# A change to a kernel

A Trainium2 kernel in raw Bass. Each change is traced through the code before it is run; then its result is given, and at the end why.

## The inputs

From the reference program:

~~~python
D_MODEL = 1024
BATCH = 1
SEQ = 512
DEPTH = 2
LRU_WIDTH = D_MODEL
LRU_BLOCKS = 8
LRU_BLOCK_W = LRU_WIDTH // LRU_BLOCKS
CONV_W = 4
LRU_C = 8.0
MLA_HEADS = 8
QK_NOPE = 128
QK_ROPE = 64
QK_HEAD = QK_NOPE + QK_ROPE
V_HEAD = D_MODEL // MLA_HEADS
Q_RANK = 256
KV_RANK = 128
ROPE_THETA = 10000.0
Q_BLOCK = 128
D_FF = -(-8 * D_MODEL // (3 * 256)) * 256
EPS = 1e-6
D_IN = LRU_WIDTH + Q_RANK + KV_RANK + QK_ROPE + 2 * D_MODEL
IN_SPLIT_POINTS = (LRU_WIDTH,
                   LRU_WIDTH + Q_RANK,
                   LRU_WIDTH + Q_RANK + KV_RANK,
                   LRU_WIDTH + Q_RANK + KV_RANK + QK_ROPE,
                   LRU_WIDTH + Q_RANK + KV_RANK + QK_ROPE + D_MODEL)
DEPTH_2 = 1
D_MIX = D_MODEL
MLSTM_WIDTH = D_MIX // 2
MLSTM_HEADS = 4
MLSTM_HEAD_DIM = MLSTM_WIDTH // MLSTM_HEADS
MLSTM_CHUNK = 64
CONV_WIDTH = 4
POOL_WIDTH = D_MIX - MLSTM_WIDTH
POOL_WINDOWS = (2, 4, 8, 16)
POOL_GROUPS = len(POOL_WINDOWS)
N_EXPERTS = 32
TOP_K = 4
def setup_inputs(seed=0):
    out = dict(first_inputs(seed))
    for name, value in second_inputs(seed + 1).items():
        if name != "x":
            out[name + "_2"] = value
    return out
def setup_inputs(seed=0):
    import zlib
    import numpy as np
    out = dict(_drawn_inputs(seed))
    spreads = {}
    factors = {'lru_ba': 8.0,
     'lru_bx': 4.388,
     'q_norm_g': 8.0,
     'kv_norm_g': 5.631,
     'ig_b_2': 64.0,
     'b_gate_2': 8.0,
     'b_up_2': 24.771,
     'b_down_2': 8.0,
     'head_norm_g_2': 2.855}
    for name, (base, spread) in spreads.items():
        noise = np.random.default_rng([zlib.crc32(name.encode()), seed]).standard_normal(out[name].shape)
        drawn = base * np.exp(spread * noise) if base else spread * noise
        out[name] = __import__('jax').numpy.asarray(drawn.astype(out[name].dtype))
    for name, factor in factors.items():
        out[name] = (out[name] * factor).astype(out[name].dtype)
    return out
~~~

## The kernel

This version passes the check below. Parts that the changes do not touch are left out, as marked.

~~~python
from contextlib import ExitStack
import numpy as np
import concourse.bass as bass
from concourse import mybir
F32 = mybir.dt.float32
F32R = mybir.dt.float32r
BF16 = mybir.dt.bfloat16
I32 = mybir.dt.int32
U32 = mybir.dt.uint32
ACT = mybir.ActivationFunctionType
ALU = mybir.AluOpType
AX = mybir.AxisListType
P = 128
D = 1024
S = 512
KD = D // P
# ... lines 17 to 19 left out
NOPE, ROPE = 128, 64
QR, KVR = 256, 128
DFF = 2816
NF = DFF // P // 2
# ... lines 24 to 28 left out
KB = 1024
# ... lines 30 to 40 left out
RAW_SLOTS, W_SLOTS = 4, 3
SLOT = 2048
class Signals:
    def __init__(self, nc, ctx, names, at):
        self.sem = {n: ctx.enter_context(nc.semaphore(n)) for n in names.split()}
        self.count = {n: 0 for n in self.sem}
        self.at, self.known = at, dict(at)
    def inc(self, name, number=None, also=(), n=1):
        self.count[name] += n
        for key in [(name, number), *also]:
            self.at[key] = (name, self.count[name])
        return self.sem[name], n
    def event(self, name, number=None):
        sem, value = self.known[name, number] if self.known else (next(iter(self.sem)), 1)
        return self.sem[sem], value
# ... lines 56 to 65 left out
    for half in range(2):
# ... lines 67 to 76 left out
    for kind, i, _ in W_CHUNKS:
# ... lines 78 to 83 left out
def split3(pe, out, lhi, llo, rhi, rlo, start, stop):
    pe.matmul(out, lhi, rhi, start=start, stop=False)
    pe.matmul(out, lhi, rlo, start=False, stop=False)
    return pe.matmul(out, llo, rhi, start=False, stop=stop)
# ... lines 88 to 108 left out
def layer_loads(sp, l, sg, m, W):
# ... lines 110 to 118 left out
    for n, (kind, i, _) in enumerate(CHUNKS):
# ... lines 120 to 122 left out
        raw = m["RAW"][:, slot, :]
# ... lines 124 to 126 left out
        elif kind in ("lru", "q", "ga", "gb"):
# ... lines 128 to 148 left out
        else:
            half, j = divmod(i, KD)
# ... lines 151 to 160 left out
def layer_act(act, sg, m, b, chunks=None):
# ... lines 162 to 213 left out
    for n, (kind, i, _) in enumerate(W_CHUNKS):
# ... lines 215 to 295 left out
    for q in range(2 * NF):
        half, j = divmod(q, NF)
# ... lines 298 to 308 left out
def layer_dve(v, sg, m, b):
# ... lines 310 to 312 left out
    def ada():
# ... lines 314 to 317 left out
        acc, raw = m["acc"][:, i % 2, :], m["RAW"][:, c % RAW_SLOTS, :]
# ... lines 319 to 415 left out
    for n, (kind, i, _) in enumerate(W_CHUNKS):
# ... lines 417 to 487 left out
            v.scalar_tensor_tensor(m["to"][:], m["tgb"][:, h, :], 1.0, b[7][:], ALU.add, ALU.mult).then_inc(*sg.inc("step_dve"))
# ... lines 489 to 502 left out
    def residual(kind, i, count, gain, also=()):
# ... lines 504 to 513 left out
    for q in range(2 * NF):
        half, j = divmod(q, NF)
# ... lines 516 to 534 left out
def layer_pe(pe, sg, m, b):
# ... lines 536 to 595 left out
    for kind, i in (("ga", 2), ("ga", 3), ("gb", 0), ("gb", 1), ("gb", 2), ("gb", 3)):
# ... lines 597 to 603 left out
        ins = split3(pe, out[:], m["ckvh"][:, tok], m["ckvl"][:, tok], ukv_hi[:, c:c + 512], ukv_lo[:, c:c + 512], True, True)
# ... lines 605 to 608 left out
    for h in range(-2, HEADS):
# ... lines 610 to 622 left out
        if h + 2 < HEADS:
# ... lines 624 to 640 left out
            ins.then_inc(*sg.inc("pe_step", also=[("kn_acc", a), *([("w_used", W_INDEX["uq", 0])] if a == 3 else []), *([("w_used", W_INDEX["uq", 1]), ("w_used", W_INDEX["ukv", 0])] if a == 7 else [])]))
# ... lines 642 to 670 left out
    for half in range(2):
        for j in range(NF):
            dense("fi", half * NF + j)
        for j in range(KD):
# ... lines 675 to 678 left out
            pe.wait_ge(*sg.event("ffl", half * NF + NF - 1))
# ... lines 680 to 682 left out
            ins.then_inc(*sg.inc("pe_step", also=[("acc", g), ("w_used", n)]))
START_SIGNALS = """st_x st_k st_c st_pos st_dve st_xt st_ev st_sin"""
def start_program(engine, who, sg, m, b, W):
# ... lines 686 to 692 left out
    if who == "dve":
# ... lines 694 to 714 left out
        v.tensor_scalar(k, a, float(np.pi), -2 * float(np.pi), ALU.is_gt, ALU.mult).then_inc(*sg.inc("st_dve"))
# ... lines 716 to 738 left out
def tensors(nc, ctx):
    m = {}
    def at(name, kib, shape, dtype=F32):
        m[name] = nc.alloc_sbuf_tensor_at(name, [shape[0], *shape[1:]], dtype, offset=BASE + int(kib * KB))
# ... lines 743 to 782 left out
    at("posi", 160, [P, S], I32)
# ... lines 784 to 791 left out
    up = lambda size: (size + 31) // 32 * 32
    o = up(int(202.125 * KB) + K_KEPT * 4)
    mix_tensors(at, o)
    moe_tensors(at)
    for name, n, dt in (("vec", NVEC, F32), ("mod", 48, F32), ("acc", 512, F32), ("idb", P, BF16), ("maskb", P, BF16),
# ... lines 797 to 799 left out
        at(name, o / KB, shape, dt)
        o += up(n * (2 if dt == BF16 else 4))
    assert BASE + o <= 229368, o
    return m
BASE = 16512
def program(nc, W, at, phases=("layers", "mix", "moe")):
    with ExitStack() as ctx:
        m = tensors(nc, ctx)
        b = [ctx.enter_context(nc.psum_tensor(f"bank{i}", [P, 512], F32)) for i in range(8)]
        start = Signals(nc, ctx, START_SIGNALS, at.setdefault("start", {}))
        layer = Signals(nc, ctx, LAYER_SIGNALS, at.setdefault("layer", {}))
        mix = Signals(nc, ctx, MIX_SIGNALS, at.setdefault("mix", {}))
        route = Signals(nc, ctx, ROUTE_SIGNALS, at.setdefault("route", {}))
# ... lines 813 to 819 stand in the diff
        done = ctx.enter_context(nc.semaphore("written"))
        after_mix = (DEPTH if layers else 0) + 2
        block = ctx.enter_context(nc.Block())
        def phase_end(eng, n):
            eng.drain().then_inc(arrived, 1)
            eng.wait_ge(go, n)
        def gather(sp):
            sp.wait_ge(arrived, 4)
            sp.sem_clear(arrived)
            sp.nop().then_inc(go, 1)
        def blocks(eng, who):
            eng.wait_ge(*route.event("bei"))
            return eng.value_load(m["bei"][0:1, NB:NB + 1], min_val=1, max_val=MAXB)
        def zero_results(pool, first, count):
            with pool.Fori(0, count) as i:
                rows = W["ybuf"][bass.ds((first + i) * P, P), :].rearrange("p (n d) -> p n d", d=P)
                zero = m["zero"][:].rearrange("p (o d) -> p o d", o=1).broadcast_to([P, KD, P])
                pool.dma_start(rows, zero).then_inc(zeroed, 16)
        def phases_of(eng, who, layer_part, moe_part):
            if who != "pool":
                start_program(eng, who, start, m, b, W)
            else:
                eng.memset(m["zero"][:], 0.0)
            phase_end(eng, 1)
            if layers:
                with eng.Fori(0, DEPTH) as l:
# ... lines 846 to 852 stand in the diff
            phase_end(eng, after_mix)
            if experts:
                route_program(eng, who, route, m, b, W, moe)
                moe_part(eng, blocks(eng, who))
                phase_end(eng, after_mix + 1)
                final_program(eng, who, final, m, W, moe)
        @block.sync
        def _(sp):
            start_program(sp, "sp", start, m, b, W)
            gather(sp)
            if layers:
                with sp.Fori(0, DEPTH) as l:
# ... lines 865 to 869 left out
                    sp.nop().then_inc(go, 1)
# ... lines 871 to 894 left out
def constants():
# ... lines 896 to 901 left out
    half = ROPE // 2
# ... lines 903 to 921 left out
    for at, name in ((V2_FIN, "final_norm_g"), (V2_N1, "norm1_g_2"), (V2_CW, "conv_w_2"), (V2_HN, "head_norm_g_2"),
                     (V2_PS, "pool_scale_2"), (V2_N2, "norm2_g_2")):
# ... lines 924 to 934 left out
EXPERTS, TOP = 32, 4
EPS_COL = K_E5
MAXB = S * TOP // P + EXPERTS
MIN_BLOCKS = S * TOP // P
# ... lines 939 to 954 left out
def mix_program(engine, who, sg, m, b, W):
# ... lines 956 to 959 left out
    if who == "sp":
        sp = engine
# ... lines 962 to 966 left out
        for n, (kind, i) in enumerate(MIX_CHUNKS):
# ... lines 968 to 974 left out
            sp.dma_start(m["RAW"][:, n % RAW_SLOTS, :].rearrange("p (k n) -> p k n", k=KD), src).then_inc(*sg.inc(f"mix_raw{n % RAW_SLOTS}", also=[("raw", n)], n=16))
        return
    if who == "act":
        act = engine
        fed = [0]
        def feed(upto):
            while fed[0] <= min(upto, CC - 1):
                n = fed[0]
                act.wait_ge(*sg.event("raw", n))
                if n >= W_SLOTS:
                    act.wait_ge(*sg.event("w_used", n - W_SLOTS))
                act.activation(m["WHI"][:, n % W_SLOTS, :], m["RAW"][:, n % RAW_SLOTS, :], ACT.Copy).then_inc(*sg.inc("mix_hi", n))
                fed[0] += 1
        for t in range(2):
# ... lines 989 to 996 left out
            act.activation(m["rstd"][:], b[4][:], ACT.Sqrt, bias=K[:, e:e + 1], scale=1.0 / D).then_inc(*sg.inc("mix_out_act", also=[("root", t)]))
        for k in range(KD):
            act.wait_ge(*sg.event("h", k))
            act.activation(HH[:, k, :], m["nh"][:, k % 2, :], ACT.Copy).then_inc(*sg.inc("mix_out_act", also=[("hh", k)]))
        feed(1)
        tanh_n = 0
        for n, (kind, i) in enumerate(MIX_CHUNKS):
            feed(n + 2)
            g = MIX_FIRST[kind, i]
            if kind == "qk":
                for j in range(2):
# ... lines 1008 to 1010 left out
                    act.activation(m["xpad"][:, j, 3:3 + S], b[(g + j) % 4][:], ACT.Copy).then_inc(*sg.inc("mix_free_act", also=[("free", g + j)]))
                for j in range(2):
# ... lines 1013 to 1015 left out
                    act.activation(m["stm"][:, j, :], m["qk"][:, 2 * i + j, :], ACT.Tanh, scale=0.5).then_inc(*sg.inc("mix_out_act", also=[("qkt", 2 * i + j)]))
            elif kind == "v":
                for j in range(4):
                    act.wait_ge(*sg.event("acc", g + j))
                    act.activation(m["v2"][:, j, i * 256:(i + 1) * 256], b[(g + j) % 4][:, 0:256], ACT.Copy).then_inc(*sg.inc("mix_free_act", also=[("free", g + j)]))
                if i == 0:
                    act.wait_ge(*sg.event("row_abs"))
                    act.activation(m["row"][0:4, 2, :], m["row"][0:4, 1, :], ACT.Exp, scale=-1.0).then_inc(*sg.inc("mix_out_act", also=[("row_exp", None)]))
                else:
                    act.wait_ge(*sg.event("row_m"))
                    act.activation(m["row"][0:4, 2, :], m["row"][0:4, 1, :], ACT.Exp, scale=-1.0).then_inc(*sg.inc("mix_out_act", also=[("row_em", None)]))
            elif kind == "o":
                for j in range(2):
                    act.wait_ge(*sg.event("acc", g + j))
                    act.activation(m["tho"][:, 2 * i + j, :], b[(g + j) % 4][:], ACT.Tanh, scale=0.5).then_inc(*sg.inc("mix_free_act", also=[("free", g + j)]))
            elif kind == "u":
                for j in range(2):
# ... lines 1033 to 1035 left out
                    act.activation(m["upad"][:, j, 16:16 + S], b[(g + j) % 4][:], ACT.Copy).then_inc(*sg.inc("mix_free_act", also=[("free", g + j), ("u", 2 * i + j)]))
                if i:
                    break
        for j in range(4):
            act.wait_ge(*sg.event("yp", j))
            act.activation(HH[:, 4 + j, :], m["yp"][:, j, :], ACT.Copy).then_inc(*sg.inc("mix_out_act", also=[("yph", j)]))
# ... lines 1042 to 1053 left out
        for h in range(MH):
            act.wait_ge(*sg.event("var", h))
            act.activation(m["hr"][:, h, :], b[h][:], ACT.Sqrt, bias=K[:, K_E5:K_E5 + 1], scale=1.0 / MD).then_inc(*sg.inc("mix_out_act", also=[("hroot", h)]))
        for h in range(MH):
            act.wait_ge(*sg.event("ym", h))
            act.activation(HH[:, h, :], m["hm"][:, h, :], ACT.Copy).then_inc(*sg.inc("mix_out_act", also=[("ymh", h)]))
        for i in range(4):
            feed(MIX_AT["out", i] + 2)
    if who == "dve":
        v = engine
        fed = [0]
        def feed(upto):
            while fed[0] <= min(upto, CC - 1):
                n = fed[0]
                v.wait_ge(*sg.event("mix_hi", n))
                v.tensor_tensor(m["WLO"][:, n % W_SLOTS, :], m["RAW"][:, n % RAW_SLOTS, :], f(m["WHI"])[:, n % W_SLOTS, :],
                                        ALU.subtract).then_inc(*sg.inc("mix_used", n, also=[("w", n)]))
# ... lines 1071 to 1093 left out
        for n, (kind, i) in enumerate(MIX_CHUNKS):
# ... lines 1095 to 1122 left out
            elif kind == "v" and i == 0:
# ... lines 1124 to 1135 left out
                v.tensor_tensor(row(0), row(0), row(4), ALU.subtract).then_inc(*sg.inc("mix_dve"))
# ... lines 1137 to 1144 left out
            elif kind == "u":
# ... lines 1146 to 1149 left out
                for j in range(2):
# ... lines 1151 to 1168 left out
                    v.tensor_tensor(pl[:, 0:w], pl[:, 0:w], u[:, 16:16 + w], ALU.subtract).then_inc(*sg.inc("mix_out_dve", also=[("pooled", gi)]))
# ... lines 1170 to 1173 left out
        for j in range(4):
            v.wait_ge(*sg.event("yp", j))
            v.wait_ge(*sg.event("yph", j))
            v.tensor_tensor(HL[:, 4 + j, :], m["yp"][:, j, :], f(HH)[:, 4 + j, :], ALU.subtract).then_inc(*sg.inc("mix_out_dve", also=[("ypl", j)]))
# ... lines 1178 to 1212 left out
        for h in range(MH):
            v.wait_ge(*sg.event("ym", h))
            v.wait_ge(*sg.event("ymh", h))
            v.tensor_tensor(HL[:, h, :], m["hm"][:, h, :], f(HH)[:, h, :], ALU.subtract).then_inc(*sg.inc("mix_out_dve", also=[("yml", h)]))
# ... lines 1217 to 1223 left out
    if who == "pe":
# ... lines 1225 to 1237 left out
        for n, (kind, i) in enumerate(MIX_CHUNKS):
# ... lines 1239 to 1243 left out
            for j in range(MIX_GROUPS[kind]):
# ... lines 1245 to 1253 left out
                ins.then_inc(*sg.inc("mix_pe", also=[("acc", g + j), *([("w_used", n)] if j == MIX_GROUPS[kind] - 1 else [])]))
# ... lines 1255 to 1269 left out
def mlstm_pe(pe, m, b, sg, one):
# ... lines 1271 to 1279 left out
    for h in range(MH):
        sel = m["sel4"][0:4, h * P:(h + 1) * P]
# ... lines 1282 to 1284 left out
        pe.matmul(b[0][:], sel, m["row"][0:4, 5, :], start=True, stop=True).then_inc(*sg.inc("mix_pe", also=[("nmb", h)]))
# ... lines 1286 to 1312 left out
    ins = pe.matmul(b[5][:, s * P:S], one, pm, start=(s == 0), stop=(s == 3))
    if s == 3:
        ins.then_inc(*sg.inc("mix_pe", also=[("numden", h)]))
def mix_tensors(at, tail):
# ... lines 1317 to 1332 left out
    for name, shape in (("vec2", [P, NV2]), ("tri", [P, P]), ("inv", [P, 16]), ("gcol", [P, 16]), ("sel4", [4, MH * P])):
        at(name, o / KB, shape)
        size = 4
        for n in shape[1:]:
            size *= n
        o += (size + 31) // 32 * 32
    return o
ROUTE_SIGNALS = """ro_small ro_bias ro_act ro_dve ro_pe ro_pool ro_store ro_step"""
NB = MAXB + 1
# ... lines 1342 to 1348 stand in the diff
        return self.known.get(("total", sem), ("", 1))[1]
    def close(self):
        for sem, count in self.count.items():
            self.at["total", sem] = (sem, count)
    def event(self, name, number=None, loop=None, back=0):
        if not self.known:
            return self.sem["mo_pe"], loop + 1
        sem, value = self.known[name, number]
        total = self.total(sem)
        return self.sem[sem], loop * total + (value + total * ((sem in MOE_SEEDED) - back))
def route_program(engine, who, sg, m, b, W, mo):
# ... lines 1360 to 1362 left out
    if who == "sp":
        sp = engine
        for dst, src in ((m["wr"][:], W["w_router_2"][0].rearrange("(k p) e -> p k e", p=P)),
                         (m["brow"][:], W["b_router_2"]),
                         (m["lt"][:], W["consts"][:, K_LT:K_LT + P]), (m["i32"][:], W["consts"][:, K_I32:K_I32 + EXPERTS]),
                         (m["i48"][:], W["consts"][:, K_I48:K_I48 + NB + 1]), (m["i128"][:], W["consts"][:, K_I128:K_I128 + P])):
            sp.dma_start(dst, src).then_inc(*sg.inc("ro_small", also=[("rsmall", None)], n=16))
        for j in range(3):
            for i, name in enumerate(("b_gate_2", "b_up_2", "b_down_2")):
                sp.dma_start(m["bf"][32 * j:32 * j + 32, i * D:(i + 1) * D], W[name][0]).then_inc(*sg.inc("ro_bias", also=[("bias", None)], n=16))
        for t in range(NT):
            sp.wait_ge(*sg.event("evac", 2 * t + 1))
            sp.dma_start(W["h2tok"][t * P:(t + 1) * P, :], m["h2t"][:, t, :]).then_inc(*sg.inc("ro_store", also=[("stored", None)], n=16))
        sp.wait_ge(*sg.event("bei"))
        return
    if who == "act":
        act = engine
        for k in range(KD):
            if k >= 2:
                act.wait_ge(*sg.event("sq_used", k - 2))
            act.activation(m["sqm"][:, k % 2, :], X[:, k, :], ACT.Square).then_inc(*sg.inc("ro_act", k, also=[("sq", k)]))
        act.wait_ge(*sg.event("stat"))
        act.activation(m["rstdm"][:], b[4][:], ACT.Sqrt, bias=K[:, K_E5:K_E5 + 1], scale=1.0 / D).then_inc(*sg.inc("ro_act", "root", also=[("root", None)]))
        for g in range(16):
            act.wait_ge(*sg.event("tg", g))
            dst = m["h2t" if g < 8 else "x2t"][:, g % 8 // 2, (g % 2) * 512:(g % 2 + 1) * 512]
            act.activation(dst, b[g % 4][:], ACT.Copy).then_inc(*sg.inc("ro_act", ("evac", g), also=[("evac", g)]))
            if g == 7:
                act.wait_ge(*sg.event("nmx"))
                for t in range(NT):
# ... lines 1393 to 1398 stand in the diff
        v.reciprocal(m["rstdm"][:], m["rstdm"][:]).then_inc(*sg.inc("ro_step"))
        v.wait_ge(*sg.last("ro_step"))
        for k in range(KD):
            v.scalar_tensor_tensor(m["h2T"][:, k, :], X[:, k, :], vec[:, V2_N2 + k:V2_N2 + k + 1], m["rstdm"][:],
                                        ALU.mult, ALU.mult).then_inc(*sg.inc("ro_dve", also=[("h2", k)]))
        v.wait_ge(*sg.event("logits"))
        L, mx, mi = m["L"], m["mxm"], m["mi"]
        v.tensor_copy(L[:], b[5][:, 0:P]).then_inc(*sg.inc("ro_step"))
        v.wait_ge(*sg.last("ro_step"))
        for t in range(NT):
            ins = v.max(mx[:, 8 * t:8 * t + 8], L[:, 32 * t:32 * t + 32])
        ins.then_inc(*sg.inc("ro_step"))
        v.wait_ge(*sg.last("ro_step"))
        for t in range(NT):
            v.max_index(mi[:, 8 * t:8 * t + 8], mx[:, 8 * t:8 * t + 8], L[:, 32 * t:32 * t + 32])
# ... lines 1414 to 1418 left out
        oh = m["oh"]
        for k in range(TOP):
            for t in range(NT):
                ins = v.tensor_scalar(oh[:, k, t * 32:t * 32 + 32], m["i32"][:], m["mif"][:, 8 * t + k:8 * t + k + 1], None, ALU.is_equal)
        ins.then_inc(*sg.inc("ro_step"))
        v.wait_ge(*sg.last("ro_step"))
        v.tensor_tensor(m["M"][:], oh[:, 0, :], oh[:, 1, :], ALU.add).then_inc(*sg.inc("ro_step"))
        v.wait_ge(*sg.last("ro_step"))
        v.tensor_tensor(m["M"][:], m["M"][:], oh[:, 2, :], ALU.add).then_inc(*sg.inc("ro_step"))
        v.wait_ge(*sg.last("ro_step"))
        v.tensor_tensor(m["M"][:], m["M"][:], oh[:, 3, :], ALU.add).then_inc(*sg.inc("ro_dve", also=[("M", None)]))
        v.wait_ge(*sg.event("ranks"))
        cnt, nb, incl, excl, be = m["cnt"][:], m["nb"][:], m["incl"][:], m["excl"][:], m["bef"][:]
        rk, rb, sr, pr = m["rk"][:], m["rb"][:], m["sr"][:], m["pr"][:]
        v.tensor_copy(rk, b[6][:, 0:P])
# ... lines 1434 to 1437 left out
        for j in range(1, NT):
            v.scalar_tensor_tensor(nb, cnt, float(P * j), nb, ALU.is_gt, ALU.add).then_inc(*sg.inc("ro_step"))
# ... lines 1440 to 1442 left out
        v.tensor_scalar(be, m["i48"][:], incl[:, 0:1], None, ALU.is_ge).then_inc(*sg.inc("ro_step"))
        v.wait_ge(*sg.last("ro_step"))
        for e in range(1, EXPERTS):
            v.scalar_tensor_tensor(be, m["i48"][:], incl[:, e:e + 1], be, ALU.is_ge, ALU.add).then_inc(*sg.inc("ro_step"))
            v.wait_ge(*sg.last("ro_step"))
# ... lines 1448 to 1453 stand in the diff
        v.tensor_scalar(rb, rk, float(P), None, ALU.is_ge).then_inc(*sg.inc("ro_step"))
        v.wait_ge(*sg.last("ro_step"))
        for j in range(2, NT):
            v.scalar_tensor_tensor(rb, rk, float(P * j), rb, ALU.is_ge, ALU.add).then_inc(*sg.inc("ro_step"))
            v.wait_ge(*sg.last("ro_step"))
        v.scalar_tensor_tensor(rk, rb, -float(P), rk, ALU.mult, ALU.add).then_inc(*sg.inc("ro_step"))
        v.wait_ge(*sg.last("ro_step"))
        for t in range(NT):
            ins = v.tensor_tensor(sr[:, t * 32:t * 32 + 32], rb[:, t * 32:t * 32 + 32], excl, ALU.add)
        ins.then_inc(*sg.inc("ro_step"))
        v.wait_ge(*sg.last("ro_step"))
        for k in range(TOP):
            for src, dst in ((sr, "bk"), (rk, "pk")):
                v.tensor_tensor(pr, oh[:, k, :], src, ALU.mult).then_inc(*sg.inc("ro_step"))
                v.wait_ge(*sg.last("ro_step"))
                v.tensor_reduce(m[dst][:, 4 * k:4 * k + 4], pr.rearrange("p (t e) -> p t e", e=32), AX.X, ALU.add).then_inc(*sg.inc("ro_step"))
# ... lines 1470 to 1476 stand in the diff
                v.wait_ge(*sg.event("ohp_used", n - 2))
            v.tensor_scalar(m["ohp"][:, n % 2, :], m["i128"][:], m["pk"][:, n:n + 1], None, ALU.is_equal)
            v.tensor_scalar(m["ohb"][:, n % 2, :], m["i48"][:], m["bk"][:, n:n + 1], vec[:, V2_TOK + t:V2_TOK + t + 1],
                                 ALU.is_equal, ALU.mult).then_inc(*sg.inc("ro_dve", also=[("ohp", n)]))
        v.wait_ge(*sg.event("tokens"))
        v.tensor_copy(m["tokcol"][:], b[7][:, 0:NB + 1]).then_inc(*sg.inc("ro_dve", also=[("tokcol", None)]))
# ... lines 1483 to 1485 left out
        for t in range(NT):
            v.tensor_scalar(m["gates"][:, 4 * t:4 * t + 4], m["gates"][:, 4 * t:4 * t + 4], m["gs"][:, t:t + 1], None, ALU.mult)
        v.wait_ge(*sg.event("bp"))
        v.tensor_scalar(m["pmb"][:], one[0:96, :], vec[0:96, V2_PM:V2_PM + 1], None, ALU.mult).then_inc(*sg.inc("ro_step"))
# ... lines 1490 to 1497 stand in the diff
        pe.nop().then_inc(mo.sem["mo_pe"], mo.total("mo_pe"))
        for k in range(KD):
            pe.wait_ge(*sg.event("sq", k))
            ins = pe.matmul(b[4][:], one, m["sqm"][:, k % 2, :], start=(k == 0), stop=(k == KD - 1))
            ins.then_inc(*sg.inc("ro_pe", also=[("sq_used", k), *([("stat", None)] if k == KD - 1 else [])]))
        pe.wait_ge(*sg.event("rsmall"))
        for t in range(NT):
            o = b[5][:, t * 32:t * 32 + 32]
            pe.matmul(o, one[0:1, :], m["brow"][:], start=True, stop=False)
# ... lines 1507 to 1521 left out
        pe.wait_ge(*sg.event("M"))
        M = lambda t: m["M"][:, t * 32:t * 32 + 32]
        for t in range(NT):
            o = b[6][:, t * 32:t * 32 + 32]
            for u in range(t):
                pe.matmul(o, one, M(u), start=(u == 0), stop=False)
# ... lines 1528 to 1533 left out
        for n in range(16):
            pe.wait_ge(*sg.event("ohp", n))
            ins = pe.matmul(b[7][:, 0:NB + 1], m["ohp"][:, n % 2, :], m["ohb"][:, n % 2, :], start=(n == 0), stop=(n == 15))
            ins.then_inc(*sg.inc("ro_pe", also=[("ohp_used", n), *([("tokens", None)] if n == 15 else [])]))
# ... lines 1538 to 1540 left out
        for half in range(2):
            for j in range(4):
                ins = pe.transpose(b[7 - half][:, j * P:(j + 1) * P], m["xg"][:, (4 * half + j) * P:(4 * half + j + 1) * P], ident)
            ins.then_inc(*sg.inc("ro_pe", also=[("tx0", half)]))
        pe.wait_ge(*sg.event("bp"))
    if who == "pool":
        pool = engine
        bf, br, bp = m["bf"], m["br"], m["bp"]
        pool.wait_ge(*sg.event("bias"))
        pool.tensor_copy(bp[:], bf[:]).then_inc(*sg.inc("ro_pool", also=[("bp", None)]))
        pool.wait_ge(*sg.last("ro_pool"))
        pool.tensor_tensor(br[:], bf[:], bp[:], ALU.subtract).then_inc(*sg.inc("ro_pool", also=[("bp", None)]))
        pool.wait_ge(*sg.last("ro_pool"))
        pool.tensor_copy(bp[32:64, :], br[32:64, :])
        pool.tensor_copy(bp[64:96, :], br[64:96, :]).then_inc(*sg.inc("ro_pool", also=[("bp", None)]))
        pool.wait_ge(*sg.last("ro_pool"))
        pool.tensor_tensor(br[64:96, :], br[64:96, :], bp[64:96, :], ALU.subtract).then_inc(*sg.inc("ro_pool", also=[("bp", None)]))
        pool.wait_ge(*sg.last("ro_pool"))
        pool.tensor_copy(bp[64:96, :], br[64:96, :]).then_inc(*sg.inc("ro_pool", also=[("bp", None)]))
        pool.wait_ge(*sg.last("ro_pool"))
        pool.wait_ge(*sg.event("tokcol"))
        pool.wait_ge(*sg.event("stored"))
        pool.wait_ge(*sg.event("tg", 15))
        pool.indirect_dma_start(m["xg"][:], None, W["h2tok"][:, :],
                                bass.IndirectOffsetOnAxis(m["tokcol"][:, 0:1], 0)).then_inc(mo.sem["mo_x"], 16)
        pool.wait_ge(mo.sem["mo_x"], 16)
        pool.nop().then_inc(*sg.inc("ro_pool", "x0", also=[("x0", None)]))
        pool.wait_ge(*sg.event("tx0", 1))
# ... lines 1569 to 1603 stand in the diff
            v.scalar_tensor_tensor(uc, uc, 1.0, gc, ALU.add, ALU.mult).then_inc(*sg.inc("mo_dve", also=[("up", f)]))
# ... lines 1605 to 1660 stand in the diff
        pool.sem_clear(sg.sem["mo_idx"])
FINAL_SIGNALS = "fi_g0 fi_g1 fi_g2 fi_g3  fi_dve fi_act fi_out fi_step"
def final_program(engine, who, sg, m, W, mo):
    if who == "sp":
        for t in range(NT):
# ... lines 1666 to 1668 left out
    if who == "pool":
        for t in range(NT):
            for k in range(TOP):
                engine.indirect_dma_start(m["fy"][:, 4 * t + k, :], None, W["ybuf"][:, :],
                                                  bass.IndirectOffsetOnAxis(m["dest"][:, 4 * k + t:4 * k + t + 1], 0)).then_inc(*sg.inc(f"fi_g{t}", also=[("fy", t)], n=16))
    if who == "dve":
# ... lines 1675 to 1680 left out
        v.wait_ge(mo.sem["mo_gain"], 16)
        for t in range(NT):
            x = m["x2t"][:, t, :]
            v.wait_ge(*sg.event("fy", t))
            for k in range(TOP):
                ins = v.scalar_tensor_tensor(x, m["fy"][:, 4 * t + k, :], m["gates"][:, 4 * t + k:4 * t + k + 1], x, ALU.mult, ALU.add)
                if k < TOP - 1:
# ... lines 1688 to 1693 left out
    if who == "act":
        for t in range(NT):
# ... lines 1696 to 1698 left out
            engine.activation(m["fs"][:, t:t + 1], m["fs"][:, t:t + 1], ACT.Sqrt, bias=m["K"][:, K_E5:K_E5 + 1], scale=1.0 / D).then_inc(*sg.inc("fi_act", ("root", t), also=[("root", t)]))
SWIGLU_LIMIT, SWIGLU_ALPHA = 7.0, 1.702
def moe_tensors(at):
    at("x2t", 16, [P, NT, D])
    at("h2T", 32, [P, KD, S])
    at("sqm", 48, [P, 2, S])
    at("h2t", 48, [P, NT, D])
# ... lines 1706 to 1719 stand in the diff
        for name, shape, *dt in names:
            at(name, o / KB, shape, *dt)
            size = 4
# ... lines 1723 to 1738 stand in the diff
    at("fq", 184, [P, 2, D])
AS_THEY_ARE = ["x", "positions", "w_ada", "w_in", "lru_wa", "lru_wx", "w_uq", "w_ukv", "w_out", "w_ffn_in", "w_ffn_out",
               "w_in_2", "w_out_2", "pool_w_2", "w_router_2", "b_router_2", "w_gate_2", "b_gate_2", "w_up_2", "b_up_2",
               "w_down_2", "b_down_2", "normf_g_2"]
def kernel(**inputs):
# ... lines 1744 to 1750 left out
    at = {}
    for _ in range(2):
        nc = _bacc.Bacc("TRN2", target_bir_lowering=False, num_devices=1)
        W = {n: nc.dram_tensor(n, a.shape, mybir.dt.from_np(a.dtype), kind="ExternalInput").ap() for n, a in arrays.items()}
        W["out"] = nc.dram_tensor("out", (1, S, D), F32, kind="ExternalOutput").ap()
# ... lines 1756 to 1758 left out
~~~

## The check

Each version is built for the chip and then run in the instruction-level simulator with its race detector on. The run must end, and the outputs must be finite and agree with the reference within bounds. A version can fail by a data race, a semaphore race, a deadlock, NaN or inf, wrong values, a read of memory that it has not written, or a refusal by the build. The simulator fills memory that was never written with NaN and refuses most reads of bytes that still belong to an earlier tile.

## Change 1, to the kernel above

~~~diff
--- before.py
+++ after.py
@@ -813,7 +813,7 @@
         moe = LoopSignals(nc, ctx, MOE_SIGNALS, at.setdefault("moe", {}))
         final = Signals(nc, ctx, FINAL_SIGNALS, at.setdefault("final", {}))
         W = dict(W, h2tok=nc.dram_tensor("h2_by_token", (S, D), F32).ap(),
-                 ybuf=nc.dram_tensor("expert_results", (MAXB * P, D), F32).ap())
+                 ybuf=nc.dram_tensor("expert_results", ((MAXB + 1) * P, D), F32).ap())
         arrived, go = [ctx.enter_context(nc.semaphore(n)) for n in ("arrived", "go")]
         zeroed = ctx.enter_context(nc.semaphore("zeroed"))
         layers, mixes, experts = ["layers" in phases, "mix" in phases, "moe" in phases]
@@ -846,7 +846,7 @@
                     layer_part(eng)
                     phase_end(eng, l + 2)
             if who == "pool":
-                zero_results(eng, MIN_BLOCKS, MAXB - MIN_BLOCKS)
+                zero_results(eng, MIN_BLOCKS + 1, MAXB - MIN_BLOCKS)
                 eng.wait_ge(zeroed, (MAXB - MIN_BLOCKS) * 16)
             elif mixes:
                 mix_program(eng, who, mix, m, b, W)
@@ -1342,7 +1342,7 @@
 MOE_SLOTS = 12
 MOE_CHUNKS = [(w, f, a) for f in range(2) for w in ("gate", "up") for a in range(2)] + \
              [("down", 0, 0), ("down", 1, 0), ("down", 0, 1), ("down", 1, 1)]
-MOE_SIGNALS = "mo_gain mo_act mo_dve mo_pe mo_idx mo_x mo_y " + " ".join(f"mo_raw{c}" for c in range(MOE_SLOTS))
+MOE_SIGNALS = "mo_gain mo_last mo_act mo_dve mo_pe mo_idx mo_x mo_y " + " ".join(f"mo_raw{c}" for c in range(MOE_SLOTS))
 MOE_SEEDED = ("mo_act", "mo_dve", "mo_pe", "mo_x", "mo_y")
 class LoopSignals(Signals):
     def total(self, sem):
@@ -1393,6 +1393,10 @@
                     ins = act.activation(m["gates"][:, 4 * t:4 * t + 4], m["mxm"][:, 8 * t:8 * t + 4], ACT.Exp,
                                          bias=m["nmx"][:, t:t + 1], accum_out=m["gs"][:, t:t + 1])
                 ins.then_inc(*sg.inc("ro_act", "gexp", also=[("gexp", None)]))
+        for half in range(2):
+            act.wait_ge(*sg.event("tx0", half))
+            act.activation(m["xTh"][:, 4 * half:4 * half + 4, :], b[7 - half][:], ACT.Copy).then_inc(*sg.inc("ro_act", also=[("x0h", half)]))
+        act.drain().then_inc(mo.sem["mo_act"], mo.total("mo_act"))
     if who == "dve":
         v = engine
         v.wait_ge(*sg.event("root"))
@@ -1448,6 +1452,8 @@
         v.tensor_scalar(be, be, float(EXPERTS - 1), None, ALU.min).then_inc(*sg.inc("ro_step"))
         v.wait_ge(*sg.last("ro_step"))
         v.tensor_copy(m["bei"][:, 0:NB], be[0:1, 0:NB])
+        v.memset(m["fresh"][:, 0:1], 1)
+        v.tensor_tensor(m["fresh"][:, 1:NB], be[0:1, 1:NB], be[0:1, 0:NB - 1], ALU.not_equal)
         v.tensor_copy(m["bei"][:, NB:NB + 1], incl[0:1, 31:32]).then_inc(*sg.inc("ro_dve", also=[("bei", None)]))
         v.tensor_tensor(excl, incl, nb, ALU.subtract).then_inc(*sg.inc("ro_step"))
         v.wait_ge(*sg.last("ro_step"))
@@ -1470,7 +1476,7 @@
                 v.wait_ge(*sg.last("ro_step"))
         v.scalar_tensor_tensor(m["df"][:], m["bk"][:], float(P), m["pk"][:], ALU.mult, ALU.add).then_inc(*sg.inc("ro_step"))
         v.wait_ge(*sg.last("ro_step"))
-        v.tensor_copy(m["dest"][:], m["df"][:])
+        v.tensor_scalar(m["dest"][:], m["df"][:], float(P), None, ALU.add)
         for n in range(16):
             t = n % 4
             if n >= 2:
@@ -1490,8 +1496,9 @@
         v.wait_ge(*sg.last("ro_step"))
         v.tensor_scalar(m["sel"][:], m["pmb"][:], m["bef"][0:96, 0:1], None, ALU.is_equal)
         for half in range(2):
-            v.wait_ge(*sg.event("tx0", half))
-            v.tensor_copy(m["xT"][:, 4 * half:4 * half + 4, :], b[7 - half][:])
+            v.wait_ge(*sg.event("x0h", half))
+            v.tensor_tensor(m["xTl"][:, 4 * half:4 * half + 4, :], b[7 - half][:].rearrange("p (k n) -> p k n", k=4),
+                            m["xTh"][:, 4 * half:4 * half + 4, :].bitcast(F32), ALU.subtract)
         v.drain().then_inc(mo.sem["mo_dve"], mo.total("mo_dve"))
     if who == "pe":
         pe = engine
@@ -1569,35 +1576,70 @@
 def moe_sp(sp, sg, m, W, count):
     with sp.Fori(0, count) as b:
         e = sp.value_load(m["bei"][0:1, bass.ds(b, 1)], min_val=0, max_val=EXPERTS - 1)
-        for c, (kind, f, a) in enumerate(MOE_CHUNKS):
-            w = W[f"w_{kind}_2"][0][e].rearrange("(k p) n -> p k n", p=P)
-            sp.wait_ge(*sg.event("used", c, loop=b, back=1))
-            sp.dma_start(m["ring"][:, c, :].rearrange("p (k n) -> p k n", k=4),
-                                 w[:, 4 * a:4 * a + 4, f * 512:(f + 1) * 512]).then_inc(*sg.inc(f"mo_raw{c}", also=[("raw", c)], n=16))
-    sp.wait_ge(sg.sem["mo_y"], count * 16 + 16)
+        fresh = sp.value_load(m["fresh"][0:1, bass.ds(b, 1)], min_val=0, max_val=1)
+        with sp.If(fresh == 1):
+            for c, (kind, f, a) in enumerate(MOE_CHUNKS):
+                w = W[f"w_{kind}_2"][0][e].rearrange("(k p) n -> p k n", p=P)
+                sp.wait_ge(*sg.event("raw_used", c, loop=b, back=1))
+                sp.dma_start(m["ring"][:, c, :].rearrange("p (k n) -> p k n", k=4),
+                             w[:, 4 * a:4 * a + 4, f * 512:(f + 1) * 512]).then_inc(*sg.inc(f"mo_raw{c}", also=[("raw", c)], n=16))
+        with sp.If(fresh == 0):
+            for c in range(MOE_SLOTS):
+                sp.wait_ge(*sg.event("raw_used", c, loop=b, back=1)).then_inc(sg.sem[f"mo_raw{c}"], 16)
+    sp.wait_ge(sg.sem["mo_y"], count * 16 + 32)
     sp.dma_start(m["gf"][:], W["normf_g_2"].rearrange("(o d) -> o d", o=1).broadcast_to([P, D])).then_inc(sg.sem["mo_gain"], 16)
 def moe_act(act, sg, m, b, W, count):
-    act.nop().then_inc(sg.sem["mo_act"], sg.total("mo_act"))
     act.nop().then_inc(sg.sem["mo_y"], 16)
     with act.Fori(0, count) as i:
-        for f in range(2):
+        def high(c):
+            act.wait_ge(*sg.event("raw", c, loop=i))
+            act.wait_ge(*sg.event("w_used", (c - 3) % MOE_SLOTS, loop=i, back=int(c < 3)))
+            act.activation(m["mhi"][:, c % 3, :], m["ring"][:, c, :], ACT.Copy).then_inc(*sg.inc("mo_act", also=[("high", c)]))
+        def gate(f):
             act.wait_ge(*sg.event("gc", f, loop=i))
-            act.activation(m["th"][:, f, :], m["gc"][:, f, :], ACT.Tanh, scale=SWIGLU_ALPHA / 2).then_inc(*sg.inc("mo_act", also=[("th", f)]))
-        for f in range(2):
+            act.activation(m["th"][:], m["gc"][:], ACT.Tanh, scale=SWIGLU_ALPHA / 2).then_inc(*sg.inc("mo_act", also=[("th", f)]))
+        def turned(f):
             act.wait_ge(*sg.event("th_t", f, loop=i))
-            act.activation(m["hT"][:, 4 * f:4 * f + 4, :], b[6][:], ACT.Copy, scale=0.5).then_inc(*sg.inc("mo_act", also=[("hT", f)]))
-        act.wait_ge(*sg.event("stored", loop=i, back=1))
+            act.activation(m["hTh"][:, 4 * f:4 * f + 4, :], b[6][:], ACT.Copy, scale=0.5).then_inc(*sg.inc("mo_act", also=[("hTh", f)]))
+        def tokens(half):
+            act.wait_ge(*sg.event("tx", half, loop=i))
+            act.activation(m["xTh"][:, 4 * half:4 * half + 4, :], b[7][:], ACT.Copy).then_inc(*sg.inc("mo_act", also=[("xTh", half)]))
+        for c in range(3):
+            high(c)
         for o in range(2):
-            act.wait_ge(*sg.event("y", o, loop=i))
+            act.wait_ge(*sg.event("y", o, loop=i, back=1))
             act.activation(m["ysb"][:, o * 512:(o + 1) * 512], b[4 + o][:], ACT.Copy).then_inc(*sg.inc("mo_act", also=[("ycopy", o)]))
         act.wait_ge(*sg.event("ycopy", 1, loop=i))
         act.dma_start(W["ybuf"][bass.ds(i * P, P), :], m["ysb"][:]).then_inc(*sg.inc("mo_y", also=[("stored", None)], n=16))
+        high(3)
+        gate(0)
+        for c in range(4, 9):
+            high(c)
+        gate(1)
+        turned(0)
+        high(9)
+        high(10)
+        tokens(0)
+        high(11)
+        turned(1)
+        tokens(1)
+    for o in range(2):
+        act.wait_ge(*sg.event("y", o, loop=count, back=1))
+        act.activation(m["ysb"][:, o * 512:(o + 1) * 512], b[4 + o][:], ACT.Copy).then_inc(sg.sem["mo_last"], 1)
+    act.wait_ge(sg.sem["mo_last"], 2)
+    act.dma_start(W["ybuf"][bass.ds(count * P, P), :], m["ysb"][:]).then_inc(sg.sem["mo_y"], 16)
 def moe_dve(v, sg, m, b, count):
+    f32 = lambda t: t.bitcast(F32)
     with v.Fori(0, count) as i:
-        for f in range(2):
-            gc, uc, th, hh = [m[n][:, f, :] for n in ("gc", "uc", "th", "hh")]
+        def low(c):
+            v.wait_ge(*sg.event("high", c, loop=i))
+            v.tensor_tensor(m["mlo"][:, c % 3, :], m["ring"][:, c, :], f32(m["mhi"])[:, c % 3, :],
+                            ALU.subtract).then_inc(*sg.inc("mo_dve", also=[("raw_used", c), ("low", c)]))
+        def gate(f):
             v.wait_ge(*sg.event("g", f, loop=i))
-            v.tensor_scalar(gc, b[2 * f][:], SWIGLU_LIMIT, None, ALU.min).then_inc(*sg.inc("mo_dve", also=[("gc", f)]))
+            v.tensor_scalar(m["gc"][:], b[2 * f][:], SWIGLU_LIMIT, None, ALU.min).then_inc(*sg.inc("mo_dve", also=[("gc", f)]))
+        def hidden(f):
+            gc, uc, th, hh = m["gc"][:], m["uc"][:], m["th"][:], m["hh"][:, f, :]
             v.wait_ge(*sg.event("u", f, loop=i))
             v.tensor_scalar(uc, b[2 * f + 1][:], SWIGLU_LIMIT, -SWIGLU_LIMIT, ALU.min, ALU.max).then_inc(*sg.inc("mo_dve", also=[("uc", f)]))
             v.wait_ge(*sg.event("uc", f, loop=i))
@@ -1605,56 +1647,89 @@
             v.wait_ge(*sg.event("up", f, loop=i))
             v.wait_ge(*sg.event("th", f, loop=i))
             v.scalar_tensor_tensor(hh, th, 1.0, uc, ALU.add, ALU.mult).then_inc(*sg.inc("mo_dve", also=[("hh", f)]))
-        for half in range(2):
-            v.wait_ge(*sg.event("tx", half, loop=i))
-            v.tensor_copy(m["xT"][:, 4 * half:4 * half + 4, :], b[7][:]).then_inc(*sg.inc("mo_dve", also=[("xT", half)]))
-        v.wait_ge(*sg.event("used", 9, loop=i))
-        v.tensor_scalar(m["sel"][:], m["pmb"][:], m["bef"][0:96, bass.ds(i + 1, 1)], None, ALU.is_equal).then_inc(*sg.inc("mo_dve", also=[("sel", None)]))
+        def turned(f):
+            v.wait_ge(*sg.event("hTh", f, loop=i))
+            v.scalar_tensor_tensor(m["hTl"][:, 4 * f:4 * f + 4, :], b[6][:].rearrange("p (k n) -> p k n", k=4), 0.5, f32(m["hTh"])[:, 4 * f:4 * f + 4, :],
+                                   ALU.mult, ALU.subtract).then_inc(*sg.inc("mo_dve", also=[("hT", f)]))
+        def tokens(half):
+            v.wait_ge(*sg.event("xTh", half, loop=i))
+            v.tensor_tensor(m["xTl"][:, 4 * half:4 * half + 4, :], b[7][:].rearrange("p (k n) -> p k n", k=4), f32(m["xTh"])[:, 4 * half:4 * half + 4, :],
+                            ALU.subtract).then_inc(*sg.inc("mo_dve", also=[("xT", half)]))
+        for c in range(4):
+            low(c)
+        gate(0)
+        low(4)
+        low(5)
+        hidden(0)
+        low(6)
+        low(7)
+        gate(1)
+        low(8)
+        turned(0)
+        low(9)
+        hidden(1)
+        low(10)
+        tokens(0)
+        low(11)
+        turned(1)
+        tokens(1)
+        v.wait_ge(*sg.event("bias_used", None, loop=i))
+        v.tensor_scalar(m["sel"][:], m["pmb"][:], m["bef"][0:96, bass.ds(i + 1, 1)], None,
+                        ALU.is_equal).then_inc(*sg.inc("mo_dve", also=[("sel", None)]))
 def moe_pe(pe, sg, m, b, count):
     ident = m["K"][:, K_ID:K_ID + P]
     with pe.Fori(0, count) as i:
-        def chunk(c, out, x, *keys):
+        def chunk(c, out, xh, xl, *keys):
             kind, f, a = MOE_CHUNKS[c]
             if a == 0:
-                pe.matmul(out, m["sel"][:], m["bp"][:, {"gate": 0, "up": D, "down": 2 * D}[kind] + f * 512:][:, 0:512],
-                          start=True, stop=False)
-            pe.wait_ge(*sg.event("raw", c, loop=i))
+                ins = pe.matmul(out, m["sel"][:], m["bp"][:, {"gate": 0, "up": D, "down": 2 * D}[kind] + f * 512:][:, 0:512],
+                                start=True, stop=False)
+                if c == 9:
+                    ins.then_inc(*sg.inc("mo_pe", also=[("bias_used", None)]))
+            pe.wait_ge(*sg.event("low", c, loop=i))
             for k in range(4):
-                ins = pe.matmul(out, x[:, 4 * a + k, :], m["ring"][:, c, k * 512:(k + 1) * 512], start=False, stop=(a == 1 and k == 3))
-            ins.then_inc(*sg.inc("mo_pe", also=[("used", c), *keys]))
+                w = slice(k * 512, (k + 1) * 512)
+                ins = split3(pe, out, xh[:, 4 * a + k, :], xl[:, 4 * a + k, :], m["mhi"][:, c % 3, w], m["mlo"][:, c % 3, w],
+                             False, a == 1 and k == 3)
+            ins.then_inc(*sg.inc("mo_pe", also=[("w_used", c), *keys]))
         def turn(out, src, *keys):
             for k in range(4):
                 ins = pe.transpose(out[:, k * P:(k + 1) * P], src[:, k * P:(k + 1) * P], ident)
             ins.then_inc(*sg.inc("mo_pe", also=[*keys]))
         pe.wait_ge(*sg.event("sel", loop=i, back=1))
         pe.wait_ge(*sg.event("xT", 1, loop=i, back=1))
-        for f in range(2):
-            pe.wait_ge(*sg.event("gc", f, loop=i, back=1))
-            chunk(4 * f, b[2 * f][:], m["xT"])
-            chunk(4 * f + 1, b[2 * f][:], m["xT"], ("g", f))
-            pe.wait_ge(*sg.event("uc", f, loop=i, back=1))
-            chunk(4 * f + 2, b[2 * f + 1][:], m["xT"])
-            chunk(4 * f + 3, b[2 * f + 1][:], m["xT"], ("u", f))
+        x, h = (m["xTh"], m["xTl"]), (m["hTh"], m["hTl"])
+        pe.wait_ge(*sg.event("gc", 0, loop=i, back=1))
+        chunk(0, b[0][:], *x)
+        chunk(1, b[0][:], *x, ("g", 0))
+        pe.wait_ge(*sg.event("uc", 0, loop=i, back=1))
+        chunk(2, b[1][:], *x)
+        chunk(3, b[1][:], *x, ("u", 0))
+        pe.wait_ge(*sg.event("gc", 1, loop=i, back=1))
+        chunk(4, b[2][:], *x)
+        chunk(5, b[2][:], *x, ("g", 1))
         pe.wait_ge(*sg.event("hh", 0, loop=i))
         pe.wait_ge(*sg.event("hT", 1, loop=i, back=1))
         turn(b[6], m["hh"][:, 0, :], ("th_t", 0))
+        pe.wait_ge(*sg.event("uc", 1, loop=i, back=1))
+        chunk(6, b[3][:], *x)
+        chunk(7, b[3][:], *x, ("u", 1))
         pe.wait_ge(*sg.event("gathered", loop=i))
         turn(b[7], m["xg"][:, 0:512], ("tx", 0))
-        pe.wait_ge(*sg.event("ycopy", 0, loop=i, back=1))
+        pe.wait_ge(*sg.event("ycopy", 1, loop=i))
         pe.wait_ge(*sg.event("hT", 0, loop=i))
-        chunk(8, b[4][:], m["hT"])
-        pe.wait_ge(*sg.event("ycopy", 1, loop=i, back=1))
-        chunk(9, b[5][:], m["hT"])
+        chunk(8, b[4][:], *h)
+        chunk(9, b[5][:], *h)
         pe.wait_ge(*sg.event("hh", 1, loop=i))
         turn(b[6], m["hh"][:, 1, :], ("th_t", 1))
         pe.wait_ge(*sg.event("xT", 0, loop=i))
         turn(b[7], m["xg"][:, 512:1024], ("tx", 1))
         pe.wait_ge(*sg.event("hT", 1, loop=i))
-        chunk(10, b[4][:], m["hT"], ("y", 0))
-        chunk(11, b[5][:], m["hT"], ("y", 1))
+        chunk(10, b[4][:], *h, ("y", 0))
+        chunk(11, b[5][:], *h, ("y", 1))
 def moe_pool(pool, sg, m, W, count):
     with pool.Fori(0, count) as i:
-        pool.wait_ge(*sg.event("tx", 1, loop=i, back=1))
+        pool.wait_ge(*sg.event("stored", loop=i))
         pool.tensor_copy(m["idx"][:], m["tokcol"][:, bass.ds(i + 1, 1)]).then_inc(sg.sem["mo_idx"], 1)
         pool.wait_ge(sg.sem["mo_idx"], 1)
         pool.indirect_dma_start(m["xg"][:], None, W["h2tok"][:, :], bass.IndirectOffsetOnAxis(m["idx"][:, 0:1], 0)).then_inc(*sg.inc("mo_x", also=[("gathered", None)], n=16))
@@ -1706,14 +1781,14 @@
     at("wr", 60, [P, KD, EXPERTS])
     at("bf", 64, [96, 3 * D])
     at("br", 76, [96, 3 * D])
-    at("bp", 88, [96, 3 * D], BF16)
-    for base, names in ((94, (("oh", [P, TOP, P]), ("L", [P, P]), ("M", [P, P]), ("sr", [P, P]), ("pr", [P, P]), ("rk", [P, P]),
+    at("bp", 94, [96, 3 * D], BF16)
+    for base, names in ((88, (("oh", [P, TOP, P]), ("L", [P, P]), ("M", [P, P]), ("sr", [P, P]), ("pr", [P, P]), ("rk", [P, P]),
                               ("rb", [P, P]), ("i128", [P, P]), ("lt", [P, P]))),
                         (196, (("rstdm", [P, S]),)),
                         (198, (("mxm", [P, 32]), ("mi", [P, 32], U32), ("mif", [P, 32]), ("nmx", [P, 4]), ("gs", [P, 4]),
                                ("pk", [P, 16]), ("bk", [P, 16]), ("df", [P, 16]), ("dest", [P, 16], U32), ("gates", [P, 16]),
                                ("cnt", [P, 32]), ("nb", [P, 32]), ("incl", [P, 32]), ("excl", [P, 32]), ("i32", [P, 32]),
-                               ("bef", [P, NB + 1]), ("bei", [1, NB + 1], I32), ("i48", [P, NB + 1]), ("brow", [1, 32]),
+                               ("bef", [P, NB + 1]), ("bei", [1, NB + 1], I32), ("fresh", [1, NB + 1], I32), ("i48", [P, NB + 1]), ("brow", [1, 32]),
                                ("ohp", [P, 2, P]), ("ohb", [P, 2, NB + 1]), ("tokcol", [P, NB + 1], U32), ("idx", [P, 1], U32),
                                ("fs", [P, 4])))):
         o = base * KB
@@ -1723,16 +1798,22 @@
             for n in shape[1:]:
                 size *= n
             o += (size + 31) // 32 * 32
-        assert o <= {94: 100, 196: 198, 198: 202.125}[base] * KB, (base, o / KB)
+        assert o <= {88: 94, 196: 198, 198: 202.125}[base] * KB, (base, o / KB)
     at("ring", 100, [P, MOE_SLOTS, SLOT])
     at("xg", 0, [P, D])
-    at("xT", 4, [P, KD, P])
-    at("hT", 8, [P, KD, P])
-    at("ysb", 12, [P, D])
-    for n, name in enumerate(("gc", "th", "uc", "hh")):
-        at(name, 32 + 4 * n, [P, 2, S])
-    at("sel", 64, [96, P], BF16)
-    at("pmb", 65, [96, P], BF16)
+    at("ysb", 0, [P, D])
+    at("xTh", 4, [P, KD, P], F32R)
+    at("xTl", 8, [P, KD, P], F32R)
+    at("hTh", 12, [P, KD, P], F32R)
+    at("hTl", 32, [P, KD, P], F32R)
+    at("gc", 36, [P, S])
+    at("th", 38, [P, S])
+    at("uc", 40, [P, S])
+    at("hh", 42, [P, 2, S])
+    at("mhi", 46, [P, 3, SLOT], F32R)
+    at("mlo", 70, [P, 3, SLOT], F32R)
+    at("sel", 196, [96, P], BF16)
+    at("pmb", 196.5, [96, P], BF16)
     at("fy", 100, [P, 16, D])
     at("gf", 48, [P, D])
     at("ot", 168, [P, NT, D])
~~~

### Trace

1. The hunks in order.
- `ybuf` grows to (MAXB+1)*P rows. Zeroing starts at block MIN_BLOCKS+1.
- Semaphore `mo_last` is new.
- Route ACT copies b[7], b[6] into `xTh` and seeds `mo_act` by a drain.
- Route DVE writes `fresh` (1 x 50 int32), shifts `dest` by P, and forms `xTl`.
- `moe_sp` loads weights only if `fresh` is 1, and otherwise raises `mo_raw{c}` by 16 itself.
- `moe_act`, `moe_dve` and `moe_pe` use a hi/lo split in three slots `mhi`/`mlo`, and store each block's result one iteration late.
- Pool waits on `stored` instead of `tx`.
- The layout moves: `bp` 94, `oh` group 88, `ysb` shares 0 with `xg`, `mhi` 46, `mlo` 70, `sel`/`pmb` 196.

2. Result rows. MAXB = 16+32 = 48. Iteration i stores to block i, but the contents come from `event("y", o, loop=i, back=1)`, which is block i-1. Block j therefore sits at j+1, and `dest` = df + P matches. The epilogue writes block `count` <= 48, and 49 blocks exist. Zeroing covers 17..48, before the phase barrier. Block 0 gets leftovers of b[4] and b[5], and no `dest` names it. Are those leftovers written? b[4] holds the route's full-width sum. b[5] is full width from `b[5][:, s*P:S]` at s=0. They are defined.

3. Space at 198: mxm, mi, mif 384; nmx, gs 64; five of 64 make 320; cnt, nb, incl, excl, i32 640; bef, bei, fresh, i48 896; brow 128; ohp 1024; ohb 416; tokcol 224; idx and fs 64. The total is 4160 against 4.125*1024 = 4224. The group at 88 is 2048 + 8*512 = 6144, exactly 94. `bp` is 6144 bytes and ends at 100, where `ring` starts; `ring` ends at 196. `mhi` is 24 KiB to 70, and `mlo` 24 KiB to 94. All fit.

4. Old contents under the new tiles. `mhi` covers the end of `h2T`, plus `h2t`, `wr` and part of `bf`. `mlo` covers `bf`, `br` and the `oh` group. ACT enters the loop only after `tx0`, which follows Pool's `wait_ge("stored")`, its waits after the bias operations, and `tg` 15. The `h2t` store, the reads of `h2T` and the reads of `bf` have therefore ended. `M` and `lt` were read by PE before `tokcol`. `pmb` at 196.5 lies in `rstdm`; its last printed reader is the `h2T` loop, and DVE passed `logits` afterwards. X was read before `tg` 15, so `xTh` and `xTl` may take its place.

5. `fresh`: `memset` and `not_equal` write columns 0..48 before the `bei` increment on the same strict-FIFO engine, and `be` was waited for before. SP waits `bei` in the route. Expert numbers rise with the block number, so equal neighbours mean the ring still holds that expert. Twelve chunks use twelve slots, and `high` and `low` only read them. In the skip branch each `mo_raw{c}` still rises by 16 per block, after `raw_used` of the previous block, so ACT's wait for i*16+16 has already been passed for i-1. No earlier DMA is in flight on that semaphore.

6. Seeds. `mo_pe` is raised at route PE start, `mo_dve` at DVE's final drain, `mo_act` at ACT's drain, and the old nop is gone. `mo_x` gets 16 from the first gather and `mo_y` 16 from the nop. `raw_used` at b=0 asks for at most one total, which the drain gives. `stored` at i asks for 16i+32: seed plus i+1 stores. SP's last wait asks for 16*count+32: seed, count stores and the late store. `y` at loop=count, back=1 is count*total+value, reached in the last trip.

7. Is `xg`/`ysb` at 0 safe? In trip 0, ACT writes `ysb` after both `tx0`, so the route's `xg` is consumed. The store reads it; Pool waits `stored` before the gather; PE waits `gathered`, transposes twice, then gives `y`. ACT of trip 1 waits `y` before writing `ysb`. The middle trip is the same. The last gather, with column count <= 48 of `tokcol`, is also turned before `y`, which the epilogue waits for. The chain also orders reuse of `idx`: `stored` i follows `y` i-1, which follows `gathered` i-1.

8. Deadlock by hand. `high` 0..2 need w_used 9..11 of the trip before. `high` 3 needs chunk 0. DVE runs low 0..3, then `gate(0)` after chunk 1. ACT `gate(0)`, then high 4, 5, 6 after chunks 1, 2, 3. DVE low 4, 5; PE chunks 4, 5. High 7, 8 need chunks 4, 5. DVE `hidden(0)` has u 0 and th 0, then low 6, 7, `gate(1)`, low 8. ACT `gate(1)`; `turned(0)` needs th_t 0, which PE issues after hh 0. High 9, 10 follow chunks 6, 7, and DVE `hidden(1)` has u 1. PE needs `gathered`, which needs only the early store. ACT `tokens(0)` follows tx 0. High 11 needs chunk 8, which needs low 8 and hT 0, both done. Then chunk 9, th_t 1, xT 0, tx 1; ACT `turned(1)` and DVE's after low 11; chunks 10, 11. No cycle closes.

9. Slots: c and c-3 share one, and 9..11 share with 0..2. ACT's `w_used` covers PE's reads of both halves. DVE reaches `low(c)` only after `high(c)`, so `mlo` is covered too. PE waits `low`, which implies `high`.

10. Single `gc`, `th`, `uc`. DVE `gate(1)` follows `hidden(0)`, which waited th 0 and its own `up`. ACT's `th` for f=1 waits gc 1, issued after hh 0. `uc` for f=1 comes after DVE's `turned(0)`, itself behind hh 0 through PE and ACT. These hold.

11. Banks. b[0..3] are guarded by gc and uc of the previous trip. b[6] waits hT, and b[7] waits xT; ACT's reads precede those DVE reads. b[4], b[5] are written after `ycopy` 1 of the same trip. At trip 0 DVE's seed comes after `x0h`, after all of ACT's evacuations. `xTh` half 0 is overwritten after tx 0, behind chunk 7 on PE. The Trainium skill's PSUM page has bank and quadrant collisions between engines as the hazard, and each pairing here has a wait.

12. Operands. `xTl`, `hTl` take one PSUM and one SBUF input, within the page's limit of one PSUM input for VectorE. F32R outputs are written by ACT and DVE as `WHI` and `WLO` are. `sel` is last read at the chunk 9 bias, since chunks 8 and 9 have a=0, and DVE waits `bias_used`. `hT` carries the 0.5 in both halves.

13. `gf` at 48 lies in `mhi`. SP loads it after the late store, which follows y 1 of the last block, PE's last read. The spent tile is free.

14. Nothing found fails. The riskiest new access is ACT's write of `ysb` over `xg`, closed by `act.wait_ge(*sg.event("y", o, loop=i, back=1))` behind tx 1. The remaining doubt is how the builder takes the two `sp.If` blocks and the increment on a wait. The forecast is a pass.

Verdict before the run: it passes the check (chance of passing: 83 in 100).

### Result

The version passed the check.

## Why change 1 passed

A near version failed with a semaphore race:

~~~text
SemaphoreRace: SP (I-1094) increments semaphore 168:mo_raw0 from 64 to 80 and is not ordered after Activation (I-10216)'s wait for it >= 64, which can be met by SP (I-1033) (incremented it to 64) and also by this update: on hardware the wait may pass after either.
~~~

From that version to this one:

~~~diff
--- before.py
+++ after.py
@@ -1586,5 +1586,5 @@
         with sp.If(fresh == 0):
             for c in range(MOE_SLOTS):
-                sp.nop().then_inc(sg.sem[f"mo_raw{c}"], 16)
+                sp.wait_ge(*sg.event("raw_used", c, loop=b, back=1)).then_inc(sg.sem[f"mo_raw{c}"], 16)
     sp.wait_ge(sg.sem["mo_y"], count * 16 + 32)
     sp.dma_start(m["gf"][:], W["normf_g_2"].rearrange("(o d) -> o d", o=1).broadcast_to([P, D])).then_inc(sg.sem["mo_gain"], 16)
~~~

The weak place is the skip branch of `moe_sp`, where SP raises `mo_raw{c}` by 16 with no weights to load. ACT's `high(c)` waits for 16(i+1) in trip i. SP's raise of the semaphore for block i+1 must therefore be ordered after that wait of ACT's, or after the increments that the wait counted.

`sp.wait_ge(*sg.event("raw_used", c, loop=b, back=1)).then_inc(sg.sem[f"mo_raw{c}"], 16)` ensures this. `raw_used` of the block before comes from DVE's `low(c)`, which waits `high`, which ACT issues behind its own `raw` wait.

The near version had `sp.nop().then_inc(...)`, with nothing to hold SP back. The message gives it in numbers: ACT waits for 64, which is trip 3, while SP's increment from 64 to 80 belongs to block 4 and is ordered neither after that wait nor after the increment to 64. The rule is the checker's: a wait must not be meetable by a further update that is ordered neither after the wait nor after the updates it counted.

If block 3 were a fresh load still in flight, that extra 16 could fill the count before the data landed, which is the Trainium skill's warning on a DMA semaphore with two arrivals outstanding (not run). The fresh branch carries the same `raw_used` wait before its `dma_start`.

On a chip. No chip run of this version is shown, and a pass in the simulator leaves that open.

The trace in hindsight. The forecast was right. Step 5 decided it: it names the `raw_used` wait of the previous block and concludes that ACT's wait has been passed and that no earlier DMA is in flight. That is the ordering whose loss the near version's message reports.

The recounts agree: 4160 of 4224 bytes, 6144 bytes from 88 to 94, zeroing of blocks 17 to 48, and `mo_y` at 16*count+32.

Step 4 rests partly on unprinted lines, for the readers of `rstdm` and the place of X. Step 14 names `ysb` over `xg` as the riskiest access, while the near version broke at `mo_raw0`. The result settles its doubt about the two `sp.If` blocks and the increment on a wait, in build and simulator only.

To carry over. When a loop skips a load but still raises its arrival semaphore, check that the substitute increment waits until the consumer has passed its wait of the previous trip, as the real load does here, or at least until the previous trip's arrival is complete.
